# A change to a kernel

A Trainium2 kernel in Tile for eight cores. Each change is traced through the code before it is run; then its result is given, and at the end why.

## The inputs

From the reference program:

~~~python
D_MODEL = 1024
BATCH = 1
SEQ = 2048
DEPTH = 1
N_META = 16
SWA_HEADS = 8
SWA_KV_HEADS = 2
SWA_HEAD_DIM = 64
SWA_WIDTH = SWA_HEADS * SWA_HEAD_DIM
SWA_KV_WIDTH = SWA_KV_HEADS * SWA_HEAD_DIM
WINDOW = 128
GLA_HEADS = 4
GLA_WIDTH = D_MODEL - SWA_WIDTH
GLA_V_DIM = GLA_WIDTH // GLA_HEADS
GLA_K_DIM = GLA_V_DIM // 2
GLA_K_WIDTH = GLA_HEADS * GLA_K_DIM
GLA_GATE_RANK = 16
GLA_TAU = 16.0
GLA_CHUNK = 64
D_FF = ((8 * D_MODEL + 3 * 256 - 1) // (3 * 256)) * 256
LN_EPS = 1e-5
RMS_EPS = 1e-6
ALPHA = (2.0 * DEPTH) ** 0.25
BETA = (8.0 * DEPTH) ** -0.25
IN_SPLITS = (SWA_WIDTH, SWA_KV_WIDTH, SWA_KV_WIDTH,
             GLA_K_WIDTH, GLA_K_WIDTH, GLA_WIDTH,
             GLA_WIDTH, GLA_GATE_RANK)
D_IN = int(sum(IN_SPLITS))
NEG_INF = -1e30
kernel_name = "hymba_gla_swa_sink_alibi_deepnorm"
_drawn_inputs = setup_float32
def setup_float32(seed: int = 0) -> dict:
    key = jax.random.key(0)
    ks = jax.random.split(key, 20)
    f32 = jnp.float32
    nrm = lambda k, shape, s: jax.random.normal(k, shape, dtype=f32) * s
    col_scale = np.ones((D_IN,), dtype=np.float32)
    off = np.concatenate([[0], np.cumsum(IN_SPLITS)])
    col_scale[off[2]:off[3]] = BETA
    col_scale[off[5]:off[6]] = BETA
    return {
        "x": nrm(ks[0], (BATCH, SEQ, D_MODEL), 1.0),
        "meta_tokens": nrm(ks[1], (N_META, D_MODEL), 1.0),
        "ln_in_g": 1.0 + nrm(ks[2], (D_MODEL,), 0.02),
        "ln_in_b": nrm(ks[3], (D_MODEL,), 0.02),
        "w_in": nrm(ks[4], (DEPTH, D_MODEL, D_IN), D_MODEL ** -0.5) * jnp.asarray(col_scale),
        "b_in": nrm(ks[5], (DEPTH, D_IN), 0.02),
        "w_gate_lr2": nrm(ks[6], (DEPTH, GLA_GATE_RANK, GLA_K_WIDTH), GLA_GATE_RANK ** -0.5),
        "b_gate_lr2": nrm(ks[7], (DEPTH, GLA_K_WIDTH), 0.1),
        "attn_sinks": nrm(ks[8], (DEPTH, SWA_HEADS), 0.5),
        "gla_norm_g": 1.0 + nrm(ks[9], (DEPTH, GLA_V_DIM), 0.02),
        "w_out": nrm(ks[10], (DEPTH, D_MODEL, D_MODEL), BETA * D_MODEL ** -0.5),
        "ln1_g": 1.0 + nrm(ks[11], (DEPTH, D_MODEL), 0.02),
        "ln1_b": nrm(ks[12], (DEPTH, D_MODEL), 0.02),
        "w_ffn_gate": nrm(ks[13], (DEPTH, D_MODEL, D_FF), D_MODEL ** -0.5),
        "w_ffn_up": nrm(ks[14], (DEPTH, D_MODEL, D_FF), D_MODEL ** -0.5),
        "w_ffn_down": nrm(ks[15], (DEPTH, D_FF, D_MODEL), BETA * D_FF ** -0.5),
        "ln2_g": 1.0 + nrm(ks[16], (DEPTH, D_MODEL), 0.02),
        "ln2_b": nrm(ks[17], (DEPTH, D_MODEL), 0.02),
    }
def setup_float32(seed=0):
    import zlib
    import numpy as np
    out = dict(_drawn_inputs(seed))
    spreads = {}
    factors = {'meta_tokens': 3.889,
     'b_in': 4.463,
     'b_gate_lr2': 5.816,
     'attn_sinks': 8.0,
     'gla_norm_g': 8.0,
     'ln1_g': 2.723,
     'ln1_b': 2.767,
     'ln2_g': 2.86,
     'ln2_b': 2.874}
    for name, (base, spread) in spreads.items():
        noise = np.random.default_rng([zlib.crc32(name.encode()), seed]).standard_normal(out[name].shape)
        drawn = base * np.exp(spread * noise) if base else spread * noise
        out[name] = __import__('jax').numpy.asarray(drawn.astype(out[name].dtype))
    for name, factor in factors.items():
        out[name] = (out[name] * factor).astype(out[name].dtype)
    return out
def setup_inputs():
    return {k: jnp.asarray(v).astype(jnp.bfloat16) for k, v in setup_float32(0).items()}
~~~

## The kernel

This version passes the check below. Parts that the changes do not touch are left out, as marked.

~~~python
import numpy as np
import concourse.bass as bass
import concourse.tile as tile
from concourse import mybir
from concourse.libnrt import PhysicalAddress, get_dma_mask_from_physical, logical_to_physical_core_id
FP32 = mybir.dt.float32
BF16 = mybir.dt.bfloat16
AF = mybir.ActivationFunctionType
ALU = mybir.AluOpType
AX = mybir.AxisListType
ALPHA = 2.0 ** 0.25
LN_EPS = 1e-5
RMS_EPS = 1e-6
TAU = 16.0
# ... lines 15 to 17 left out
def kernel(tc, ins, outs):
# ... lines 19 to 21 left out
    b_in = ins["b_in"]
# ... lines 23 to 30 left out
    with ExitStack() as st:
        const = st.enter_context(tc.sbuf_pool(name="const", bufs=1))
# ... lines 33 to 39 left out
        h1T = const.tile([128, 8, 256], BF16, name="h1T")
        mix = st.enter_context(ExitStack())
        act = mix.enter_context(tc.sbuf_pool(name="act", bufs=1))
        wk = mix.enter_context(tc.sbuf_pool(name="wk", bufs=2))
        def mm_ps(name="mm"):
            return ps.tile([128, 512], FP32, name=name, tag="mm", bufs=6)
        def tp_ps(name="tp"):
            return ps.tile([128, 1024], BF16, name=name, tag="tp", bufs=2)
        ACTF = nc.scalar.activation
        man = ExitStack()
        man.enter_context(tc.manual_schedule(engines={ET.PE, ET.Activation, ET.DVE, ET.Pool}))
        every = act.tile([128, 8, 260], BF16, name="every")
        ccs = ExitStack()
        cc1 = ccs.enter_context(tc.collective(replica_groups=GROUPS, shared_outs=[every[:]], sems=1))
        warm = const.tile([128, 1], FP32, name="warm")
        nc.vector.memset(warm[:], 0.0)
        wz = const.tile([128, 512], BF16, name="wz")
        nc.vector.memset(wz[:], 0.0)
# ... lines 58 to 63 stand in the diff
        nc.vector.memset(neghalf[:], -0.5)
        vs = act.tile([128, 3, 2, 65], BF16, name="vs")
        nc.vector.memset(vs[:], 1.0)
        ad = [act.tile([128, 2, 2, 128], BF16, name=f"ad{hh}") for hh in range(2)]
        for hh in range(2):
            nc.vector.memset(ad[hh][64:128, :, :, 0:64], 0.0)
        sbd = act.tile([128, 2, 2, 128], BF16, name="sbd")
# ... lines 71 to 76 left out
        xm = act.tile([16, 1024], BF16, name="xm")
        xh = act.tile([128, 1024], BF16, name="xh")
# ... lines 79 to 82 left out
        nc.sync.dma_start(out=xh[:], in_=x[0, bass.ds(halo_off, 128), :])
        tab = const.tile([128, 16], FP32, name="tab")
        nc.sync.dma_start(out=tab[:], in_=table_d[bass.ds(pid, 1), :].to_broadcast([128, 16]))
        def rows(t, r0, n, src, eng=None):
            (eng or nc.scalar).dma_start(out=t[r0:r0 + n, :], in_=src.rearrange("(a p) -> a p", p=128))
        nc.scalar.dma_start(out=xm[:], in_=ins["meta_tokens"][:, :])
        rows(vra, 0, 8, ins["ln_in_g"][:])
# ... lines 90 to 95 stand in the diff
        def load_wi(a, b):
            nc.sync.dma_start(out=wi[:, :, a:b], in_=w_in_v[:, :, a:b])
# ... lines 98 to 110 stand in the diff
        nc.sync.dma_start(out=wo[:], in_=w_out.rearrange("(k p) c -> p k c", p=128))
        wgu = []
        wgu_src = [ins[nm][0].rearrange("(k p) f -> p k f", p=128) for nm in ("w_ffn_gate", "w_ffn_up")]
        def load_gu(c, t):
# ... lines 115 to 118 left out
        def gu_tile(name="wgu"):
            return wts.tile([128, 2, 8, 256], BF16, name=name, tag="wgu", bufs=4)
        for c in range(4):
            load_gu(c, gu_tile())
        g2 = const.tile([128, 1024], BF16, name="g2")
        b2 = const.tile([128, 1024], BF16, name="b2")
        nc.sync.dma_start(out=g2[:], in_=ins["ln2_g"][0:1, :].to_broadcast([128, 1024]))
        nc.sync.dma_start(out=b2[:], in_=ins["ln2_b"][0:1, :].to_broadcast([128, 1024]))
# ... lines 127 to 136 stand in the diff
        meta_o = (128, 0)
        for blk in range(2):
            p0, p1 = prev_c[blk]
            nc.gpsimd.iota(dist[:, blk, p0:p1], pattern=[[-1, 128]], base=128, channel_multiplier=1,
                           allow_small_or_imprecise_dtypes=True)
            nc.gpsimd.affine_select(out=dist[:, blk, p0:p1], in_=dist[:, blk, p0:p1], compare_op=ALU.is_gt,
                                    fill=1e30, base=0, pattern=[[1, 128]], channel_multiplier=-1)
# ... lines 144 to 146 left out
            nc.gpsimd.affine_select(out=dist[:, blk, c0:c1], in_=dist[:, blk, c0:c1], compare_op=ALU.is_ge,
                                    fill=1e30, base=0, pattern=[[-1, 128]], channel_multiplier=1)
# ... lines 149 to 152 left out
        bias = const.tile([128, 2, 8, 274], FP32, name="bias")
        def bias_mul(h, eng):
            if eng == 0:
                nc.vector.tensor_scalar(out=bias[:, :, h, :], in0=dist[:], scalar1=-(2.0 ** -(h + 1)), scalar2=None, op0=ALU.mult)
            else:
                nc.scalar.mul(out=bias[:, :, h, :], in_=dist[:], mul=-(2.0 ** -(h + 1)))
# ... lines 159 to 166 stand in the diff
        def pow_rs(rs, n=1):
            nc.gpsimd.tensor_tensor(out=rs, in0=rs, in1=neghalf[0:rs.shape[0], 0:n], op=ALU.pow)
        def ln_stats_dve(srcs, p, eps):
            stt = wk.tile([128, 2, 6], FP32, name="stt", tag="stt", bufs=4)
            for jj in range(2):
                nc.vector.bn_stats(out=stt[0:p, jj, :], in_=srcs[jj])
            mv = wk.tile([128, 2], FP32, name="mv", tag="mv", bufs=4)
            nc.vector.bn_aggr(out=mv[0:p, :], in_=stt[0:p].rearrange("p a b -> p (a b)"))
            rs = wk.tile([128, 1], FP32, name="rs", tag="rs", bufs=4)
            nc.vector.tensor_scalar(out=rs[0:p], in0=mv[0:p, 1:2], scalar1=eps, scalar2=None, op0=ALU.add)
            pow_rs(rs[0:p])
            return mv, rs
        pts = [act.tile([128, 274, 8], BF16, name=f"pt{b}") for b in range(2)]
        junk_v = pts[1][:].rearrange("p k h -> p (k h)")[:, 0:1024]
        def sums_act(src, p):
            mv = wk.tile([128, 2], FP32, name="mva", tag="mva", bufs=3)
            ACTF(out=junk_v[0:p], in_=src, func=AF.Identity, scale=1.0 / 1024, accum_out=mv[0:p, 0:1])
            ACTF(out=junk_v[0:p], in_=src, func=AF.Square, scale=1.0 / 32, accum_out=mv[0:p, 1:2])
            return mv
        def sums_fin(mv, p, eps):
            sq = wk.tile([128, 1], FP32, name="sq", tag="sq", bufs=3)
            nc.vector.tensor_tensor(out=sq[0:p], in0=mv[0:p, 0:1], in1=mv[0:p, 0:1], op=ALU.mult)
            rs = wk.tile([128, 1], FP32, name="rsa", tag="rsa", bufs=3)
            nc.vector.scalar_tensor_tensor(out=rs[0:p], in0=mv[0:p, 1:2], scalar=eps, in1=sq[0:p], op0=ALU.add, op1=ALU.subtract)
            pow_rs(rs[0:p])
            return rs
        def ln_apply(src, p, mv, rs):
            nc.vector.tensor_scalar(out=src, in0=src, scalar1=mv[0:p, 0:1], scalar2=rs[0:p, :],
                                    op0=ALU.subtract, op1=ALU.mult)
        def evac_affine(eng, out_ap, in_ap, g_ap, b_ap):
            if eng == 0:
                nc.vector.tensor_scalar(out=out_ap, in0=in_ap, scalar1=g_ap, scalar2=b_ap,
                                        op0=ALU.mult, op1=ALU.add)
            else:
                ACTF(out=out_ap, in_=in_ap, func=AF.Identity, bias=b_ap, scale=g_ap)
# ... lines 202 to 242 stand in the diff
            p = mm_ps()
            n = r1 - r0
            for k in KO:
                nc.tensor.matmul(p[0:m, 0:n], lhsT=wi[:, k, cols:cols + m], rhs=hT[:, k, r0:r1],
                                 start=(k == 0), stop=(k == 7))
# ... lines 248 to 257 stand in the diff
            if eng == 0:
                nc.vector.tensor_scalar(out=qT[:, t, :], in0=p[:, 0:256], scalar1=col(V_Q + t), scalar2=0.125,
                                        op0=ALU.add, op1=ALU.mult)
            else:
                ACTF(out=qT[:, t, :], in_=p[:, 0:256], func=AF.Identity, scale=0.125, bias=vce[:, t:t + 1])
        q_proj(0, 1)
        q_proj(1, 0)
        tpx = [tp_ps("tp_aux").rearrange("p (k c) -> p k c", k=4) for _ in range(2)]
        for k in range(8):
            nc.tensor.transpose(tpx[k // 4][:, k % 4, 128:144], xm[:, k * 128:(k + 1) * 128], ident[0:16, 0:16])
        for k in range(8):
            nc.tensor.transpose(tpx[k // 4][:, k % 4, 0:128], xh[:, k * 128:(k + 1) * 128], ident[:])
        for k in KO:
# ... lines 271 to 277 stand in the diff
        nc.gpsimd.tensor_scalar(out=nslp[:], in0=nsl[:], scalar1=tab[:, 0:1], scalar2=None, op0=ALU.mult)
        halo_m = const.tile([128, 1], FP32, name="halo_m")
        nc.gpsimd.tensor_scalar(out=halo_m[:], in0=tab[:, 1:2], scalar1=-1.0, scalar2=None, op0=ALU.mult)
        def bias_fix(h0, h1):
            nc.vector.tensor_scalar(out=bias[:, 0, h0:h1, 0:128], in0=bias[:, 0, h0:h1, 0:128],
                                    scalar1=halo_m[:], scalar2=None, op0=ALU.add)
            for blk in range(2):
                m0 = meta_o[blk]
                nc.gpsimd.tensor_tensor(out=bias[:, blk, h0:h1, m0:m0 + 16], in0=bias[:, blk, h0:h1, m0:m0 + 16],
                                        in1=nslp[:, h0:h1].unsqueeze(2).to_broadcast([128, h1 - h0, 16]), op=ALU.add)
                nc.gpsimd.tensor_copy(out=bias[:, blk, h0:h1, m0 + 16:m0 + 17], in_=sk[:, h0:h1].unsqueeze(2))
        bias_fix(0, 4)
        for h in (5, 6, 7):
            nc.gpsimd.tensor_scalar(out=bias[:, :, h, :], in0=dist[:], scalar1=-(2.0 ** -(h + 1)), scalar2=None, op0=ALU.mult)
        p = projT(2304, 128, 402, m=16)
        glT = act.tile([16, 274], BF16, name="glT")
        nc.vector.tensor_scalar(out=glT[:], in0=p[0:16, 0:274], scalar1=col(V_GL, 0, 16), scalar2=None, op0=ALU.add)
        kT = act.tile([128, 2, 402], BF16, name="kT")
        p = projT(512, 0, 402)
# ... lines 297 to 301 left out
        cs = act.tile([128, 2, 274], FP32, name="cs")
        for ct in range(2):
# ... lines 304 to 318 left out
        b128 = act.tile([128, 2, 2], FP32, name="b128")
        for par in range(2):
# ... lines 321 to 323 left out
        dms = []
        for ct in range(2):
# ... lines 326 to 330 left out
            dm = wk.tile([128, 4, 64], FP32, name="dm", tag="dm")
            nc.gpsimd.tensor_tensor(out=dm[:], in0=bc, in1=rf[:].to_broadcast([128, 4, 64]), op=ALU.subtract)
            nc.gpsimd.tensor_scalar(out=dm[:], in0=dm[:], scalar1=85.0 * TAU, scalar2=-85.0 * TAU, op0=ALU.min, op1=ALU.max)
            d1 = wk.tile([128, 2, 2, 64], FP32, name="d1", tag="d1")
# ... lines 335 to 339 left out
        def score(blk, h):
            kc = (0, 128)[blk]
            jq, par, g = h // 2, h % 2, h // 4
# ... lines 343 to 350 left out
        def scores(blk, g):
            for h in range(4 * g, 4 * g + 4):
                score(blk, h)
        at = {}
        def at_m(blk):
            m0 = meta_o[blk]
            tpm = tp_ps("tpm")
            nc.tensor.transpose(tpm[:, 0:128], pts[blk][:, m0:m0 + 16, :].rearrange("p k h -> p (k h)"), ident[:])
            ptm = wk.tile([128, 128], BF16, name="ptm", tag="ptm")
            ACTF(out=ptm[:], in_=tpm[:, 0:128], func=AF.Copy)
            at[blk, "m"] = ptm
            at[blk, "o"] = wk.tile([128, 512], BF16, name="osb", tag="osb")
        def chunks(blk):
            return (((0, 128), 0), ((146, 274), 1)) if blk == 0 else (((18, 146), 1), ((146, 274), 2))
        def at_t(blk, g):
            P = pts[blk]
            tpa = tp_ps("tpa")
            for ci, ((c0, c1), _) in enumerate(chunks(blk)):
                for t in range(4):
                    nc.tensor.transpose(tpa[:, ci * 512 + t * 128:ci * 512 + (t + 1) * 128], P[:, c0:c1, g * 4 + t], ident[:])
            pta = wk.tile([128, 2, 512], BF16, name="pta", tag="pta", bufs=2)
            if g == 0:
                nc.vector.tensor_copy(out=pta[:].rearrange("p a b -> p (a b)"), in_=tpa[:])
            else:
                nc.scalar.copy(out=pta[:].rearrange("p a b -> p (a b)"), in_=tpa[:])
            at[blk, g] = pta
        def at_v(blk, g):
            pta, ptm, osb, P, m0 = at[blk, g], at[blk, "m"], at[blk, "o"], pts[blk], meta_o[blk]
            o_ps = mm_ps("o_ps")
            for t in range(4):
                for ci in range(2):
                    nc.tensor.matmul(o_ps[:, t * 65:(t + 1) * 65], lhsT=pta[:, ci, t * 128:(t + 1) * 128],
                                     rhs=vs[:, chunks(blk)[ci][1], g, :], start=(t == 0 and ci == 0), stop=False, skip_group_check=True)
            nc.tensor.matmul(o_ps[:, 0:260], lhsT=ptm[:], rhs=vbd[:, g * 4:(g + 1) * 4, :].rearrange("p h d -> p (h d)"),
                             start=False, stop=True, skip_group_check=True)
            ov = o_ps[:, 0:260].rearrange("p (t d) -> p t d", t=4)
            den = wk.tile([128, 4, 1], FP32, name="den", tag="den")
            nc.vector.tensor_tensor(out=den[:], in0=ov[:, :, 64:65], in1=P[:, m0 + 16, g * 4:(g + 1) * 4].unsqueeze(2), op=ALU.add)
            nc.vector.reciprocal(out=den[:], in_=den[:])
            nc.vector.tensor_tensor(out=osb[:, g * 256:(g + 1) * 256].rearrange("p (t d) -> p t d", t=4), in0=ov[:, :, 0:64],
                                    in1=den[:].to_broadcast([128, 4, 64]), op=ALU.mult)
        def at_o(blk):
            osb = at[blk, "o"]
            tpo = tp_ps("tpo")
            for t in range(4):
                nc.tensor.transpose(tpo[:, t * 128:(t + 1) * 128], osb[:, t * 128:(t + 1) * 128], ident[:])
            ACTF(out=oT[:, 0:4, blk * 128:(blk + 1) * 128], in_=tpo[:, 0:512].rearrange("p (t q) -> p t q", t=4),
                 func=AF.Copy, scale=1.0 / ALPHA)
# ... lines 399 to 401 left out
        for ct in range(2):
# ... lines 403 to 407 left out
        nc.gpsimd.tensor_tensor(out=snd[:, 258:260].unsqueeze(2), in0=btot[:, :, 0:1], in1=snd[:, 256:258].unsqueeze(2), op=ALU.subtract)
        scores(0, 0)
        kgT = act.tile([128, 2, 274], BF16, name="kgT")
        for ct in range(2):
            p = projT(1024 + ct * 128, 128, 402)
            if ct == 0:
# ... lines 414 to 419 stand in the diff
            nc.vector.tensor_tensor(out=ks[:, ct, 18:274], in0=kgT[:, ct, 18:274], in1=e[:, 18:274], op=ALU.mult)
        q_proj(2, 0)
# ... lines 422 to 429 stand in the diff
            nc.vector.tensor_tensor(out=vg[:, tt, :], in0=p[:], in1=bb[:, 128:640], op=ALU.add)
        kst = act.tile([128, 2, 256], BF16, name="kst")
        kstm = act.tile([16, 256], BF16, name="kstm")
        tp = tp_ps("tp_ks")
        for tt in range(2):
# ... lines 435 to 437 left out
        for ct in range(2):
            nc.tensor.transpose(tp[0:16, 512 + ct * 128:512 + (ct + 1) * 128], ks[:, ct, 0:16], ident[:])
        nc.vector.tensor_copy(out=kst[:].rearrange("p a b -> p (a b)"), in_=tp[:, 0:512])
        nc.scalar.copy(out=kstm[:], in_=tp[0:16, 512:768])
# ... lines 442 to 453 left out
        for ct in range(2):
# ... lines 455 to 461 left out
        inc1 = cc1.remote_dma_broadcast_einops(every[:], snd[:], remote_sem=cc1.sems[0], repeat="R p f -> S p R f")
        cc1.wait_inc(cc1.sems[0], inc1, acquire=[every[:]])
        ccs.close()
        vgm = act.tile([16, 512], BF16, name="vgm")
        tp = tp_ps("tp_vm")
        for jx in range(4):
            nc.tensor.transpose(tp[0:16, jx * 128:(jx + 1) * 128], vmT[:, jx, :], ident[:])
        nc.tensor.transpose(tp[:, 512:640], vrT[:].rearrange("p k h -> p (k h)"), ident[:])
        nc.scalar.copy(out=vgm[:], in_=tp[0:16, 0:512])
        nc.vector.tensor_tensor(out=vbd[:, :, 0:64].rearrange("p (g t) d -> p g t d", g=2),
# ... lines 472 to 550 stand in the diff
            pv = p[:].rearrange("p (tt ct i) -> p tt ct i", tt=2, ct=2)
            for tt in range(2):
                o = tt * 128
                for ct in range(2):
                    nc.tensor.matmul(pv[0:64, tt, ct, 0:64], lhsT=km[hs, ct, o:o + 64], rhs=qm[hs, ct, o:o + 64], start=True, stop=True)
                    nc.tensor.matmul(pv[64:128, tt, ct, 64:128], lhsT=km[hs, ct, o + 64:o + 128], rhs=qm[hs, ct, o + 64:o + 128], start=True, stop=True)
                    nc.tensor.matmul(pv[0:64, tt, ct, 64:128], lhsT=x1[hs, ct, o:o + 64], rhs=x1[hs, ct, o + 64:o + 128], start=True, stop=True)
# ... lines 558 to 566 stand in the diff
            for ct in range(2):
                nc.tensor.matmul(p[:, ct * 128:(ct + 1) * 128], lhsT=x2[hs, ct, 0:128], rhs=x2[hs, ct, 128:256], start=True, stop=True)
# ... lines 569 to 601 stand in the diff
            for half in range(2):
                for j in range(4):
                    nc.tensor.matmul(pp[half][:, j * 128:(j + 1) * 128], lhsT=hT[:, half * 4 + j, own(tt)],
                                     rhs=ident[:], start=(j == 0), stop=False, skip_group_check=True)
# ... lines 606 to 612 left out
        def og_mm(tt):
# ... lines 614 to 623 left out
            for ct in range(2):
                nc.tensor.matmul(o_ps[:, ct * 256:(ct + 1) * 256], lhsT=qi[:, ct, tt * 128:(tt + 1) * 128],
                                 rhs=sbd[:, ct].rearrange("p h d -> p (h d)"), start=False, stop=True, skip_group_check=True)
        def og_norm(tt):
            o_ps = ogs[tt]
            p0f = pts[0][:].rearrange("p k h -> p (k h)")
            sq = p0f[:, 1024:2048].bitcast(FP32).rearrange("p (h d) -> p h d", h=4)
            ACTF(out=sq.rearrange("p h d -> p (h d)"), in_=o_ps[:], func=AF.Square, scale=128.0 ** -0.5)
# ... lines 632 to 639 stand in the diff
                nc.vector.scalar_tensor_tensor(out=og[:, hs], in0=o_ps[:, hs], scalar=rs4[:, h:h + 1], in1=sr[:, tt, hs],
                                               op0=ALU.mult, op1=ALU.mult)
            ogs[tt] = og
        def og_t(tt):
            og = ogs[tt]
            tp = tp_ps("tp_og")
# ... lines 646 to 652 stand in the diff
            stt = wk.tile([128, 2, 6], FP32, name="stt", tag="stt", bufs=4)
            for jj in range(2):
                nc.vector.bn_stats(out=stt[:, jj, :], in_=pp[jj][:])
            mv = wk.tile([128, 2], FP32, name="mv", tag="mv", bufs=4)
# ... lines 657 to 664 stand in the diff
            nc.vector.tensor_scalar(out=xn[:, 0:512], in0=pp[0][:], scalar1=mv[:, 0:1], scalar2=rs[:],
                                    op0=ALU.subtract, op1=ALU.mult)
            ACTF(out=xn[:, 512:1024], in_=pp[1][:], func=AF.Identity, bias=nmr[:], scale=rs[:])
        def ln1_b(tt):
            xn = xo[:, tt, :]
            tps = [tp_ps("tp_h1") for _ in range(2)]
# ... lines 671 to 675 left out
        def gate_up(f, c0, c1):
# ... lines 677 to 679 left out
            pu = mm_ps("pu")
            for gi, p in enumerate((pg, pu)):
                for k in KO:
                    nc.tensor.matmul(p[:, 0:n], lhsT=t[:, gi, k, jf * 128:(jf + 1) * 128], rhs=h1T[:, k, c0:c1],
                                     start=(k == 0), stop=(k == 7))
            sg = sgp.tile([128, 256], BF16, name="sg", tag="sg", bufs=3)
# ... lines 686 to 709 stand in the diff
        for f in range(SPLIT):
            gate_up(f, 0, 128)
            if f == 0:
                ln1_a(1)
            if f == 2:
                ln1_b(1)
# ... lines 716 to 719 left out
        act = st.enter_context(tc.sbuf_pool(name="ffn", bufs=1, reuse_waits="tile"))
        wk = st.enter_context(tc.sbuf_pool(name="wkf", bufs=2, reuse_waits="tile"))
# ... lines 722 to 733 left out
        with tc.collective(replica_groups=GROUPS, shared_outs=[evs[:]], sems=3) as cc:
            piece = 0
            for tt in range(2):
# ... lines 737 to 755 left out
                rs = wk.tile([128, 1], FP32, name="rs", tag="rs")
# ... lines 757 to 760 left out
                for half in range(2):
                    hs = slice(half * 512, (half + 1) * 512)
# ... lines 763 to 773 left out
                    for arm in tc.SwitchCoreId([mybir.EngineType.Pool, mybir.EngineType.SP], n=256):
                        rank = arm.logical % 8
                        base = arm.logical - rank
# ... lines 777 to 790 left out
~~~

## The check

Each version is built for the chip and then run in the instruction-level simulator with its race detector on. The run must end, and the outputs must be finite and agree with the reference within bounds. A version can fail by a data race, a semaphore race, a deadlock, NaN or inf, wrong values, a read of memory that it has not written, or a refusal by the build. The simulator fills memory that was never written with NaN and refuses most reads of bytes that still belong to an earlier tile. Tile gives a tile its slot at its first write; tiles of one tag take their slots in the order in which the code first writes them, while other ready work may be reordered; a deadlock over slots is found when the kernel is built.

## Change 1, to the kernel above

~~~diff
--- before.py
+++ after.py
@@ -58,6 +58,7 @@
         vra = const.tile([34, 128], BF16, name="vra")
         vrb = const.tile([32, 128], BF16, name="vrb")
         nc.vector.memset(vrb[:], 0.0)
+        vrc = const.tile([17, 128], BF16, name="vrc")
         hT = act.tile([128, 8, 402], BF16, name="hT")
         nc.vector.memset(hT[:, :, 144:146], 0.0)
         neghalf = const.tile([128, 4], FP32, name="neghalf")
@@ -90,6 +91,16 @@
         rows(vra, 8, 8, ins["ln_in_b"][:])
         rows(vra, 16, 18, b_in[0, 0:2304])
         ACTF(out=warm[:], in_=warm[:], func=AF.Softplus)
+        ident = const.tile([128, 128], BF16, name="ident")
+        nc.gpsimd.memset(ident[:], 0.0)
+        nc.gpsimd.affine_select(out=ident[:], in_=ident[:], compare_op=ALU.not_equal, fill=1.0,
+                                base=0, pattern=[[-1, 128]], channel_multiplier=1)
+        wg2 = const.tile([16, 256], BF16, name="wg2")
+        sk = const.tile([128, 8], BF16, name="sk")
+        nc.gpsimd.dma_start(out=vrb[0:1, 0:16], in_=b_in[0:1, 2304:2320])
+        nc.gpsimd.dma_start(out=wg2[:], in_=ins["w_gate_lr2"][0])
+        rows(vrb, 1, 2, ins["b_gate_lr2"][0, :], nc.gpsimd)
+        nc.gpsimd.dma_start(out=sk[:], in_=ins["attn_sinks"][0:1, :].to_broadcast([128, 8]))
         w_in = ins["w_in"]
         wi = wts.tile([128, 8, 2320], BF16, name="wi", tag="wi")
         w_in_v = w_in[0].rearrange("(k p) e -> p k e", p=128)
@@ -98,13 +109,12 @@
         load_wi(0, 256)
         load_wi(2304, 2320)
         load_wi(512, 768)
-        load_wi(1024, 1280)
+        load_wi(768, 1280)
         bb = const.tile([128, 1152], BF16, name="bb")
         nc.sync.dma_start(out=bb[:, 0:128], in_=b_in[0:1, 640:768].to_broadcast([128, 128]))
         load_wi(256, 512)
         load_wi(1280, 1792)
         nc.sync.dma_start(out=bb[:, 128:1152], in_=b_in[0:1, 1280:2304].to_broadcast([128, 1024]))
-        load_wi(768, 1024)
         load_wi(1792, 2304)
         wo = wts.tile([128, 8, 1024], BF16, name="wo")
         w_out = ins["w_out"][0]
@@ -127,10 +137,6 @@
         wgm = wts.tile([128, 4, 2, 8, 256], BF16, name="wgm", tag="wi")
         for c in range(4):
             load_gu(4 + c, wgm[:, c])
-        ident = const.tile([128, 128], BF16, name="ident")
-        nc.gpsimd.memset(ident[:], 0.0)
-        nc.gpsimd.affine_select(out=ident[:], in_=ident[:], compare_op=ALU.not_equal, fill=1.0,
-                                base=0, pattern=[[-1, 128]], channel_multiplier=1)
         dist = const.tile([128, 2, 274], FP32, name="dist")
         prev_c = ((0, 128), (18, 146))
         cur_c = ((146, 274), (146, 274))
@@ -159,8 +165,10 @@
         wps = mm_ps("wps")
         for i in range(18):
             nc.tensor.matmul(wps[:], lhsT=wz[:, 0:128], rhs=wz[:], start=True, stop=True)
-        V_LG, V_LB, V_Q, V_K, V_VS, V_QG, V_KG, V_VG, V_1G, V_1B, V_BG, V_GN, V_GL = 0, 8, 16, 20, 21, 22, 24, 26, 34, 42, 50, 52, 53
+        V_LG, V_LB, V_Q, V_K, V_VS, V_QG, V_KG, V_VG, V_GL, V_BG, V_GN, V_1G, V_1B = 0, 8, 16, 20, 21, 22, 24, 26, 34, 35, 37, 38, 46
         vca = const.tile([128, 34], FP32, name="vca")
+        vce = const.tile([128, 6], FP32, name="vce")
+        vcg = const.tile([128, 2], FP32, name="vcg")
         vcb = const.tile([128, 20], FP32, name="vcb")
         def col(i, p0=0, p1=128, n=1):
             return vca[p0:p1, i:i + n] if i < 34 else vcb[p0:p1, i - 34:i - 34 + n]
@@ -202,41 +210,34 @@
         xs = [xo[:, t, :] for t in range(2)]
         mask8 = const.tile([128, 8], FP32, name="mask8")
         nc.vector.tensor_reduce(out=mask8[:], in_=ident[:].rearrange("p (k h) -> p h k", h=8), axis=AX.X, op=ALU.add)
-        mv_m = sums_act(xm[:], 16)
+        lnm = ln_stats_dve([xm[:, 0:512], xm[:, 512:1024]], 16, LN_EPS)
         bias_mul(3, 1)
         ln0 = ln_stats_dve([xs[0][:, 0:512], xs[0][:, 512:1024]], 128, LN_EPS)
         mv_1 = sums_act(xs[1], 128)
-        mv_h = sums_act(xh[:], 128)
         bias_mul(4, 1)
-        rs_m = sums_fin(mv_m, 16, LN_EPS)
-        bias_mul(0, 0)
-        rs_1 = sums_fin(mv_1, 128, LN_EPS)
-        ln_apply(xs[0], 128, *ln0)
+        ln_apply(xm[:], 16, *lnm)
         vca_ps = ps.tile([128, 1024], BF16, name="vca_ps", tag="mm", bufs=6)
         nc.tensor.transpose(vca_ps[:, 0:34], vra[:], ident[0:34, 0:34])
         nc.vector.tensor_copy(out=vca[:], in_=vca_ps[:, 0:34])
+        ln_apply(xs[0], 128, *ln0)
         tpo_ = [tp_ps("tp_own").rearrange("p (k c) -> p k c", k=4) for _ in range(2)]
         def tpose_own(t):
             for k in range(8):
                 nc.tensor.transpose(tpo_[k // 4][:, k % 4, t * 128:(t + 1) * 128], xs[t][:, k * 128:(k + 1) * 128], ident[:])
         tpose_own(0)
-        rs_h = sums_fin(mv_h, 128, LN_EPS)
+        rs_1 = sums_fin(mv_1, 128, LN_EPS)
+        lnh = ln_stats_dve([xh[:, 0:512], xh[:, 512:1024]], 128, LN_EPS)
         ln_apply(xs[1], 128, mv_1, rs_1)
         tpose_own(1)
-        ln_apply(xm[:], 16, mv_m, rs_m)
-        ln_apply(xh[:], 128, mv_h, rs_h)
+        rows(vrc, 0, 1, ins["gla_norm_g"][0, :], nc.gpsimd)
+        rows(vrc, 1, 8, ins["ln1_g"][0, :], nc.gpsimd)
+        rows(vrc, 9, 8, ins["ln1_b"][0, :], nc.gpsimd)
+        nc.vector.tensor_scalar(out=vce[:], in0=vca[:, 16:22], scalar1=0.125, scalar2=None, op0=ALU.mult)
+        nc.vector.tensor_scalar(out=vcg[:], in0=vca[:, V_QG:V_QG + 2], scalar1=0.125, scalar2=None, op0=ALU.mult)
         KO = (0, 4, 1, 5, 2, 6, 3, 7)
         for k in KO:
             evac_affine(k // 4, hT[:, k, 146:402], tpo_[k // 4][:, k % 4, :], col(V_LG + k), col(V_LB + k))
-        wg2 = const.tile([16, 256], BF16, name="wg2")
-        sk = const.tile([128, 8], BF16, name="sk")
-        nc.gpsimd.dma_start(out=vrb[19:20, 0:16], in_=b_in[0:1, 2304:2320])
-        nc.gpsimd.dma_start(out=wg2[:], in_=ins["w_gate_lr2"][0])
-        rows(vrb, 16, 2, ins["b_gate_lr2"][0, :], nc.gpsimd)
-        rows(vrb, 18, 1, ins["gla_norm_g"][0, :], nc.gpsimd)
-        rows(vrb, 0, 8, ins["ln1_g"][0, :], nc.gpsimd)
-        rows(vrb, 8, 8, ins["ln1_b"][0, :], nc.gpsimd)
-        nc.gpsimd.dma_start(out=sk[:], in_=ins["attn_sinks"][0:1, :].to_broadcast([128, 8]))
+        ln_apply(xh[:], 128, *lnh)
         bias_mul(1, 0)
         bias_mul(2, 0)
         def projT(cols, r0, r1, m=128):
@@ -248,10 +249,6 @@
             return p
         def own(tt):
             return slice(146 + tt * 128, 146 + (tt + 1) * 128)
-        vce = const.tile([128, 6], FP32, name="vce")
-        nc.vector.tensor_scalar(out=vce[:], in0=vca[:, 16:22], scalar1=0.125, scalar2=None, op0=ALU.mult)
-        vcg = const.tile([128, 2], FP32, name="vcg")
-        nc.vector.tensor_scalar(out=vcg[:], in0=vca[:, V_QG:V_QG + 2], scalar1=0.125, scalar2=None, op0=ALU.mult)
         qT = act.tile([128, 4, 256], BF16, name="qT")
         def q_proj(t, eng):
             p = projT(t * 128, 146, 402)
@@ -271,7 +268,7 @@
             evac_affine(k // 4, hT[:, k, 0:144], tpx[k // 4][:, k % 4, 0:144], col(V_LG + k), col(V_LB + k))
         vcb_ps = tp_ps("vcb_ps")
         nc.tensor.transpose(vcb_ps[:, 0:32], vrb[:], ident[0:32, 0:32])
-        nc.vector.tensor_copy(out=vcb[:], in_=vcb_ps[:, 0:20])
+        nc.vector.tensor_copy(out=vcb[:, 0:3], in_=vcb_ps[:, 0:3])
         nbg = act.tile([128, 2], FP32, name="nbg")
         nc.vector.tensor_scalar(out=nbg[:], in0=col(V_BG, n=2), scalar1=-1.0, scalar2=None, op0=ALU.mult)
         nslp = const.tile([128, 8], FP32, name="nslp")
@@ -414,6 +411,16 @@
                 ACTF(out=kgT[:, ct, :], in_=p[:, 0:274], func=AF.Identity, bias=col(V_KG + ct))
             else:
                 nc.vector.tensor_scalar(out=kgT[:, ct, :], in0=p[:, 0:274], scalar1=col(V_KG + ct), scalar2=None, op0=ALU.add)
+        qgT = act.tile([128, 2, 256], BF16, name="qgT")
+        def qg_proj(ct, eng):
+            p = projT(768 + ct * 128, 146, 402)
+            if eng == 0:
+                nc.vector.tensor_scalar(out=qgT[:, ct, :], in0=p[:, 0:256], scalar1=col(V_QG + ct), scalar2=0.125,
+                                        op0=ALU.add, op1=ALU.mult)
+            else:
+                ACTF(out=qgT[:, ct, :], in_=p[:, 0:256], func=AF.Identity, scale=0.125, bias=vcg[:, ct:ct + 1])
+        qg_proj(0, 1)
+        qg_proj(1, 0)
         for ct in range(2):
             e = es[ct]
             nc.vector.tensor_tensor(out=ks[:, ct, 0:16], in0=kgT[:, ct, 0:16], in1=e[:, 0:16], op=ALU.mult)
@@ -422,8 +429,48 @@
         q_proj(3, 1)
         bias_fix(4, 8)
         scores(0, 1)
+        qi = act.tile([128, 2, 256], BF16, name="qi")
+        qm = act.tile([128, 2, 256], BF16, name="qm")
+        km = act.tile([128, 2, 256], BF16, name="km")
+        x1 = act.tile([128, 2, 256], BF16, name="x1")
+        x2 = act.tile([128, 2, 256], BF16, name="x2")
+        def decays(ct):
+            b = cs[:, ct, 18:274]
+            kk = kgT[:, ct, 18:274]
+            dm, d1 = dms[ct]
+            dmf = dm[:].rearrange("p c t -> p (c t)")
+            e1 = wk.tile([128, 256], BF16, name="e1", tag="e1")
+            ACTF(out=e1[:], in_=dmf, func=AF.Exp, scale=-1.0 / TAU)
+            nc.vector.tensor_tensor(out=qm[:, ct, :], in0=qgT[:, ct, :], in1=e1[:], op=ALU.mult)
+            e2 = wk.tile([128, 256], BF16, name="e2", tag="e2")
+            ACTF(out=e2[:], in_=dmf, func=AF.Exp, scale=1.0 / TAU)
+            nc.vector.tensor_tensor(out=km[:, ct, :], in0=kk, in1=e2[:], op=ALU.mult)
+            e3 = wk.tile([128, 256], BF16, name="e3", tag="e3")
+            e3v = e3[:].rearrange("p (h c t) -> p h c t", h=2, c=2)
+            for par in range(2):
+                ACTF(out=e3v[:, :, par, :], in_=d1[:, :, par, :], func=AF.Exp, scale=(1 - 2 * par) / TAU)
+            for par, src in ((0, kk), (1, qgT[:, ct, :])):
+                v = lambda a: a.rearrange("p (h c t) -> p h c t", h=2, c=2)[:, :, par, :]
+                nc.vector.tensor_tensor(out=v(x1[:, ct, :]), in0=v(src), in1=v(e3[:]), op=ALU.mult)
+            e4 = wk.tile([128, 256], BF16, name="e4", tag="e4")
+            for par in range(2):
+                sl = slice(par * 128, (par + 1) * 128)
+                ACTF(out=e4[:, sl], in_=b[:, sl], func=AF.Exp, scale=(1 - 2 * par) / TAU, bias=b128[:, ct, par:par + 1])
+            nc.vector.tensor_tensor(out=x2[:, ct, 0:128], in0=kk[:, 0:128], in1=e4[:, 0:128], op=ALU.mult)
+            nc.vector.tensor_tensor(out=x2[:, ct, 128:256], in0=qgT[:, ct, 128:256], in1=e4[:, 128:256], op=ALU.mult)
+            e = wk.tile([128, 256], BF16, name="ei", tag="ei")
+            ACTF(out=e[:], in_=b, func=AF.Exp, scale=-1.0 / TAU)
+            nc.gpsimd.tensor_tensor(out=qi[:, ct, :], in0=qgT[:, ct, :], in1=e[:], op=ALU.mult)
+        vcc_ps = tp_ps("vcc_ps")
+        nc.tensor.transpose(vcc_ps[:, 0:17], vrc[:], ident[0:17, 0:17])
+        nc.vector.tensor_copy(out=vcb[:, 3:20], in_=vcc_ps[:, 0:17])
+        causal = const.tile([128, 128], FP32, name="causal")
+        nc.gpsimd.memset(causal[:], 1.0)
+        nc.gpsimd.affine_select(out=causal[:], in_=causal[:], compare_op=ALU.is_ge, fill=0.0,
+                                base=0, pattern=[[1, 128]], channel_multiplier=-1)
         vg = act.tile([128, 2, 512], BF16, name="vg")
         for tt in range(2):
+            decays(tt)
             p = mm_ps()
             for k in range(8):
                 nc.tensor.matmul(p[:], lhsT=hT[:, k, own(tt)], rhs=wi[:, k, 1280:1792], start=(k == 0), stop=(k == 7))
@@ -472,79 +519,23 @@
                                 in0=tp[:, 512:640].rearrange("p (g d) -> p g d", g=2).unsqueeze(2).to_broadcast([128, 2, 4, 64]),
                                 in1=mask8[:].rearrange("p (g t) -> p g t", g=2).unsqueeze(3).to_broadcast([128, 2, 4, 64]), op=ALU.mult)
         nc.gpsimd.tensor_copy(out=vbd[:, :, 64:65], in_=mask8[:].unsqueeze(2))
-        qgT = act.tile([128, 2, 256], BF16, name="qgT")
-        def qg_proj(ct, eng):
-            p = projT(768 + ct * 128, 146, 402)
-            if eng == 0:
-                nc.vector.tensor_scalar(out=qgT[:, ct, :], in0=p[:, 0:256], scalar1=col(V_QG + ct), scalar2=0.125,
-                                        op0=ALU.add, op1=ALU.mult)
-            else:
-                ACTF(out=qgT[:, ct, :], in_=p[:, 0:256], func=AF.Identity, scale=0.125, bias=vcg[:, ct:ct + 1])
         rg = act.tile([128, 2, 512], BF16, name="rg")
         def rg_proj(tt):
             p = mm_ps()
             for k in range(8):
                 nc.tensor.matmul(p[:], lhsT=hT[:, k, own(tt)], rhs=wi[:, k, 1792:2304], start=(k == 0), stop=(k == 7))
             nc.vector.tensor_tensor(out=rg[:, tt, :], in0=p[:], in1=bb[:, 640:1152], op=ALU.add)
-        at_m(0)
-        at_t(0, 0)
-        qg_proj(0, 1)
-        at_t(0, 1)
-        qg_proj(1, 0)
-        sm_ps = mm_ps("sm_ps")
-        for ct in range(2):
-            for hh in range(2):
-                h = 2 * ct + hh
-                nc.tensor.matmul(sm_ps[hh * 64:(hh + 1) * 64, ct * 128:(ct + 1) * 128],
-                                 lhsT=kstm[:, ct * 128 + hh * 64:ct * 128 + (hh + 1) * 64],
-                                 rhs=vgm[:, h * 128:(h + 1) * 128], start=True, stop=True)
+        a2 = []
         smeta = act.tile([128, 256], BF16, name="smeta")
-        nc.scalar.copy(out=smeta[:], in_=sm_ps[:, 0:256])
-        at_v(0, 0)
-        at_v(0, 1)
-        rg_proj(0)
-        qi = act.tile([128, 2, 256], BF16, name="qi")
-        qm = act.tile([128, 2, 256], BF16, name="qm")
-        km = act.tile([128, 2, 256], BF16, name="km")
-        x1 = act.tile([128, 2, 256], BF16, name="x1")
-        x2 = act.tile([128, 2, 256], BF16, name="x2")
-        def decays(ct):
-            b = cs[:, ct, 18:274]
-            kk = kgT[:, ct, 18:274]
-            dm, d1 = dms[ct]
-            dmf = dm[:].rearrange("p c t -> p (c t)")
-            e1 = wk.tile([128, 256], BF16, name="e1", tag="e1")
-            ACTF(out=e1[:], in_=dmf, func=AF.Exp, scale=-1.0 / TAU)
-            nc.vector.tensor_tensor(out=qm[:, ct, :], in0=qgT[:, ct, :], in1=e1[:], op=ALU.mult)
-            e2 = wk.tile([128, 256], BF16, name="e2", tag="e2")
-            ACTF(out=e2[:], in_=dmf, func=AF.Exp, scale=1.0 / TAU)
-            nc.vector.tensor_tensor(out=km[:, ct, :], in0=kk, in1=e2[:], op=ALU.mult)
-            e3 = wk.tile([128, 256], BF16, name="e3", tag="e3")
-            e3v = e3[:].rearrange("p (h c t) -> p h c t", h=2, c=2)
-            for par in range(2):
-                ACTF(out=e3v[:, :, par, :], in_=d1[:, :, par, :], func=AF.Exp, scale=(1 - 2 * par) / TAU)
-            for par, src in ((0, kk), (1, qgT[:, ct, :])):
-                v = lambda a: a.rearrange("p (h c t) -> p h c t", h=2, c=2)[:, :, par, :]
-                nc.vector.tensor_tensor(out=v(x1[:, ct, :]), in0=v(src), in1=v(e3[:]), op=ALU.mult)
-            e4 = wk.tile([128, 256], BF16, name="e4", tag="e4")
-            for par in range(2):
-                sl = slice(par * 128, (par + 1) * 128)
-                ACTF(out=e4[:, sl], in_=b[:, sl], func=AF.Exp, scale=(1 - 2 * par) / TAU, bias=b128[:, ct, par:par + 1])
-            nc.vector.tensor_tensor(out=x2[:, ct, 0:128], in0=kk[:, 0:128], in1=e4[:, 0:128], op=ALU.mult)
-            nc.vector.tensor_tensor(out=x2[:, ct, 128:256], in0=qgT[:, ct, 128:256], in1=e4[:, 128:256], op=ALU.mult)
-            e = wk.tile([128, 256], BF16, name="ei", tag="ei")
-            ACTF(out=e[:], in_=b, func=AF.Exp, scale=-1.0 / TAU)
-            nc.gpsimd.tensor_tensor(out=qi[:, ct, :], in0=qgT[:, ct, :], in1=e[:], op=ALU.mult)
-        causal = const.tile([128, 128], FP32, name="causal")
-        nc.gpsimd.memset(causal[:], 1.0)
-        nc.gpsimd.affine_select(out=causal[:], in_=causal[:], compare_op=ALU.is_ge, fill=0.0,
-                                base=0, pattern=[[1, 128]], channel_multiplier=-1)
-        decays(0)
-        at_o(0)
-        decays(1)
-        scores(1, 0)
-        rg_proj(1)
-        a2 = []
+        def smeta_f():
+            sm_ps = mm_ps("sm_ps")
+            for ct in range(2):
+                for hh in range(2):
+                    h = 2 * ct + hh
+                    nc.tensor.matmul(sm_ps[hh * 64:(hh + 1) * 64, ct * 128:(ct + 1) * 128],
+                                     lhsT=kstm[:, ct * 128 + hh * 64:ct * 128 + (hh + 1) * 64],
+                                     rhs=vgm[:, h * 128:(h + 1) * 128], start=True, stop=True)
+            nc.scalar.copy(out=smeta[:], in_=sm_ps[:, 0:256])
         def intra(hh):
             hs = slice(hh * 64, (hh + 1) * 64)
             p = mm_ps()
@@ -558,9 +549,15 @@
             a = ad[hh]
             pf = p[:].rearrange("p (s i) -> p s i", s=4)
             af = a[:].rearrange("p tt ct i -> p (tt ct) i")
-            nc.vector.tensor_tensor(out=af[0:64], in0=pf[0:64], in1=causal[0:64, :].unsqueeze(1).to_broadcast([64, 4, 128]), op=ALU.mult)
-            nc.vector.tensor_tensor(out=af[64:128, :, 64:128], in0=pf[64:128, :, 64:128],
-                                    in1=causal[64:128, 64:128].unsqueeze(1).to_broadcast([64, 4, 64]), op=ALU.mult)
+            if hh == 0:
+                nc.vector.tensor_tensor(out=af[0:64], in0=pf[0:64], in1=causal[0:64, :].unsqueeze(1).to_broadcast([64, 4, 128]), op=ALU.mult)
+                nc.vector.tensor_tensor(out=af[64:128, :, 64:128], in0=pf[64:128, :, 64:128],
+                                        in1=causal[64:128, 64:128].unsqueeze(1).to_broadcast([64, 4, 64]), op=ALU.mult)
+            else:
+                nc.scalar.copy(out=af[0:64], in_=pf[0:64])
+                nc.scalar.copy(out=af[64:128, :, 64:128], in_=pf[64:128, :, 64:128])
+                nc.gpsimd.affine_select(out=af, in_=af, compare_op=ALU.is_ge, fill=0.0, base=0,
+                                        pattern=[[0, 4], [1, 128]], channel_multiplier=-1)
         def cross(hh):
             hs = slice(hh * 64, (hh + 1) * 64)
             p = mm_ps()
@@ -569,33 +566,41 @@
             a = act.tile([128, 2, 128], BF16, name=f"a2{hh}")
             nc.scalar.copy(out=a[:].rearrange("p c i -> p (c i)"), in_=p[:, 0:256])
             a2.append(a)
-        for hh in range(2):
-            intra(hh)
-        for hh in range(2):
-            cross(hh)
         bm = act.tile([128, 2, 8], FP32, name="bm")
         wgt = act.tile([128, 2, 9], FP32, name="wgt")
-        pcs = []
-        for ct in range(2):
-            nc.vector.tensor_tensor(out=bm[:, ct, :], in0=every[:, :, 256 + ct], in1=every[:, :, 258 + ct], op=ALU.add)
-            nc.vector.tensor_tensor(out=bm[:, ct, :], in0=bm[:, ct, :], in1=tab[:, 2:10], op=ALU.mult)
-            pc = wk.tile([128, 8], FP32, name="pc", tag="pc")
-            nc.vector.tensor_tensor_scan(out=pc[:], data0=bm[:, ct, :], data1=bm[:, ct, :], initial=0.0, op0=ALU.add, op1=ALU.bypass)
-            ACTF(out=wgt[:, ct, 0:8], in_=pc[:], func=AF.Exp, scale=-1.0, bias=pc[:, 7:8])
-            ACTF(out=wgt[:, ct, 8:9], in_=pc[:, 7:8], func=AF.Exp)
-        for ct in range(2):
-            nc.vector.tensor_tensor(out=wgt[:, ct, 0:8], in0=wgt[:, ct, 0:8], in1=tab[:, 2:10], op=ALU.mult)
-        si_ps = mm_ps("si_ps")
-        dgs = {}
-        for ct in range(2):
-            for r in (0, 1, 2, 3, 4, 5, 6, 8):
-                dg = wk.tile([128, 128], BF16, name="dg", tag="dg", bufs=6)
-                nc.vector.tensor_scalar(out=dg[:], in0=ident[:], scalar1=wgt[:, ct, r:r + 1], scalar2=None, op0=ALU.mult)
-                src = every[:, r, ct * 128:(ct + 1) * 128] if r < 8 else smeta[:, ct * 128:(ct + 1) * 128]
-                nc.tensor.matmul(si_ps[:, ct * 128:(ct + 1) * 128], lhsT=dg[:], rhs=src, start=(r == 0), stop=(r == 8))
-        for hh in range(2):
-            hs = slice(hh * 64, (hh + 1) * 64)
-            nc.vector.tensor_copy(out=sbd[hs, :, hh, :], in_=si_ps[hs, 0:256].rearrange("p (c d) -> p c d", c=2))
+        def prefix():
+            for ct in range(2):
+                nc.vector.tensor_tensor(out=bm[:, ct, :], in0=every[:, :, 256 + ct], in1=every[:, :, 258 + ct], op=ALU.add)
+            nc.vector.tensor_tensor(out=bm[:], in0=bm[:], in1=tab[:, 2:10].unsqueeze(1).to_broadcast([128, 2, 8]), op=ALU.mult)
+            pcs = []
+            for ct in range(2):
+                pc = wk.tile([128, 8], FP32, name="pc", tag="pc")
+                nc.vector.tensor_tensor_scan(out=pc[:], data0=bm[:, ct, :], data1=bm[:, ct, :], initial=0.0, op0=ALU.add, op1=ALU.bypass)
+                ACTF(out=wgt[:, ct, 0:8], in_=pc[:], func=AF.Exp, scale=-1.0, bias=pc[:, 7:8])
+                ACTF(out=wgt[:, ct, 8:9], in_=pc[:, 7:8], func=AF.Exp)
+            for ct in range(2):
+                nc.vector.tensor_tensor(out=wgt[:, ct, 0:8], in0=wgt[:, ct, 0:8], in1=tab[:, 2:10], op=ALU.mult)
+            si_ps = mm_ps("si_ps")
+            dgs = {}
+            RR = (0, 1, 2, 3, 4, 5, 6, 8)
+            for r in RR:
+                for ct in range(2):
+                    dg = dgs[ct, r] = wk.tile([128, 128], BF16, name="dg", tag="dg", bufs=8)
+                    if ct == 0:
+                        nc.vector.tensor_scalar(out=dg[:], in0=ident[:], scalar1=wgt[:, ct, r:r + 1], scalar2=None, op0=ALU.mult)
+                    else:
+                        ACTF(out=dg[:], in_=ident[:], func=AF.Copy, scale=wgt[:, ct, r:r + 1])
+                    src = every[:, r, ct * 128:(ct + 1) * 128] if r < 8 else smeta[:, ct * 128:(ct + 1) * 128]
+                    nc.tensor.matmul(si_ps[:, ct * 128:(ct + 1) * 128], lhsT=dg[:], rhs=src,
+                                     start=(r == 0 and ct == 0), stop=(r == 8), skip_group_check=True)
+            for hh in range(2):
+                hs = slice(hh * 64, (hh + 1) * 64)
+                nc.vector.tensor_copy(out=sbd[hs, :, hh, :], in_=si_ps[hs, 0:256].rearrange("p (c d) -> p c d", c=2))
+        sr = act.tile([128, 2, 512], BF16, name="sr")
+        th = act.tile([128, 2, 512], BF16, name="th")
+        def silu_r(tt):
+            ACTF(out=th[:, tt, :], in_=rg[:, tt, :], func=AF.Tanh, scale=0.5)
+            nc.gpsimd.scalar_tensor_tensor(out=sr[:, tt, :], in0=th[:, tt, :], scalar=1.0, in1=rg[:, tt, :], op0=ALU.add, op1=ALU.mult)
         ops = {}
         def op_a(tt):
             pp = ops[tt] = [mm_ps("op") for _ in range(2)]
@@ -632,8 +637,7 @@
             rs4 = wk.tile([128, 4], FP32, name="rs4", tag="rs4")
             nc.vector.tensor_reduce(out=rs4[:], in_=sq, axis=AX.X, op=ALU.add)
             nc.vector.tensor_scalar(out=rs4[:], in0=rs4[:], scalar1=RMS_EPS, scalar2=None, op0=ALU.add)
-            ACTF(out=rs4[:], in_=rs4[:], func=AF.Sqrt)
-            nc.vector.reciprocal(out=rs4[:], in_=rs4[:])
+            pow_rs(rs4[:], 4)
             og = p0f[:, tt * 512:(tt + 1) * 512]
             for h in range(4):
                 hs = slice(h * 128, (h + 1) * 128)
@@ -646,7 +650,7 @@
             for h in range(4):
                 nc.tensor.transpose(tp[:, h * 128:(h + 1) * 128], og[:, h * 128:(h + 1) * 128], ident[:])
             nc.vector.tensor_scalar(out=oT[:, 4:8, tt * 128:(tt + 1) * 128], in0=tp[:, 0:512].rearrange("p (h q) -> p h q", h=4),
-                                    scalar1=col(V_GN), scalar2=1.0 / ALPHA, op0=ALU.mult, op1=ALU.mult)
+                                    scalar1=col(V_GN), scalar2=0.5 / ALPHA, op0=ALU.mult, op1=ALU.mult)
         xns = {}
         def ln1_a(tt):
             pp = ops[tt]
@@ -657,8 +661,7 @@
             nc.vector.bn_aggr(out=mv[:], in_=stt[:].rearrange("p a b -> p (a b)"))
             rs = wk.tile([128, 1], FP32, name="rs", tag="rs", bufs=4)
             nc.vector.tensor_scalar(out=rs[:], in0=mv[:, 1:2], scalar1=LN_EPS / ALPHA ** 2, scalar2=None, op0=ALU.add)
-            ACTF(out=rs[:], in_=rs[:], func=AF.Sqrt)
-            nc.vector.reciprocal(out=rs[:], in_=rs[:])
+            pow_rs(rs[:])
             xn = xo[:, tt, :]
             nmr = wk.tile([128, 1], FP32, name="nmr", tag="nmr")
             nc.vector.scalar_tensor_tensor(out=nmr[:], in0=mv[:, 0:1], scalar=-1.0, in1=rs[:], op0=ALU.mult, op1=ALU.mult)
@@ -686,24 +689,39 @@
             ACTF(out=sg[:, 0:n], in_=pg[:, 0:n], func=AF.Silu)
             nc.vector.scalar_tensor_tensor(out=aTs[f][:, c0:c1], in0=pu[:, 0:n], scalar=1.0 / ALPHA, in1=sg[:, 0:n],
                                            op0=ALU.mult, op1=ALU.mult)
+        for hh in range(2):
+            intra(hh)
+        for hh in range(2):
+            cross(hh)
+        at_m(0)
+        at_t(0, 0)
+        rg_proj(0)
+        at_t(0, 1)
+        smeta_f()
+        scores(1, 0)
+        at_v(0, 0)
+        at_v(0, 1)
+        silu_r(0)
+        rg_proj(1)
+        at_o(0)
         scores(1, 1)
-        sr = act.tile([128, 2, 512], BF16, name="sr")
-        ACTF(out=sr[:].rearrange("p a b -> p (a b)"), in_=rg[:].rearrange("p a b -> p (a b)"), func=AF.Silu)
+        prefix()
+        silu_r(1)
         og_mm(0)
+        og_norm(0)
         og_mm(1)
         op_a(0)
-        og_norm(0)
         at_m(1)
         at_t(1, 0)
+        at_t(1, 1)
         og_t(0)
-        at_t(1, 1)
+        og_norm(1)
         op_k(0, range(4, 8))
         at_v(1, 0)
+        at_v(1, 1)
         ln1_a(0)
-        at_v(1, 1)
-        og_norm(1)
+        og_t(1)
         at_o(1)
-        og_t(1)
         op_a(1)
         ln1_b(0)
         op_k(1, range(4, 8))
~~~

### Trace

1. Hunks in order.
   - 58: adds `vrc` [17,128] without a memset.
   - 90: moves `ident`, `wg2`, `sk` and the `vrb` loads earlier; `vrb` rows become 0 (gate bias) and 1–2.
   - 98: merges the load of columns 768–1024 into `load_wi(768, 1280)`.
   - 127: removes the old `ident`.
   - 159: renumbers the `V_` columns; declares `vce` and `vcg`.
   - 202: reworks the input LN (stats for xm and xh on DVE), adds the `vrc` loads, and changes the `bias_mul` calls.
   - 248, 271: removes the old `vce`/`vcg`; copies `vcb[:, 0:3]`.
   - 414, 422: moves `qg_proj` and `decays` earlier; adds `vcc_ps` for `vcb[:, 3:20]`.
   - 472, 558, 569: turns blocks into functions; a Pool mask in `intra(1)`; `dg` bufs 8, split between DVE and ACT; silu through tanh.
   - 632, 646, 657: `pow_rs` replaces Sqrt; the factor becomes `0.5 / ALPHA`.
   - 686: new order of the tail.

2. `vrc` coverage. Row 0 receives `gla_norm_g` (128 values), rows 1–8 `ln1_g` (1024 = 8×128), rows 9–16 `ln1_b`. That is 17 rows of 17, so `nc.tensor.transpose(vcc_ps[:, 0:17], vrc[:], ident[0:17, 0:17])` reads only loaded bytes.

3. Column numbering. `col(i)` for i ≥ 34 gives `vcb[:, i-34]`. V_GL=34 is column 0, which is `vrb` row 0. V_BG=35 gives columns 1–2, rows 1–2. V_GN=37 is column 3, `vrc` row 0. V_1G=38 gives columns 4–11; V_1B=46 gives 12–19. The two copies `vcb[:, 0:3]` and `vcb[:, 3:20]` fill all 20. `vrb` row 0 past element 16 is zero from `nc.vector.memset(vrb[:], 0.0)`.

4. Weights. Do all columns still arrive? 0–256, 2304–2320, 512–768, 768–1280, 256–512, 1280–1792 and 1792–2304 cover 2320 exactly. `qg_proj` reads 768–1024, covered by the merged load.

5. Hunk 202 removes several calls; each needs its replacement. `sums_act(xm)`/`sums_fin` becomes `lnm`, consumed by `ln_apply(xm[:], 16, *lnm)`. `mv_h` and `rs_h` become `lnh`, consumed by `ln_apply(xh[:], 128, *lnh)`, ahead of the `tpx` transposes. `stt` has 4 buffers against three uses here. `rs_1` stays. The line `bias_mul(0, 0)` is also deleted. Is it added again?

6. Writers of `bias` after the change, by head: `bias_mul(3, 1)` and `bias_mul(4, 1)` on ACT, `bias_mul(1, 0)` and `bias_mul(2, 0)` on DVE, and on Pool `for h in (5, 6, 7)`. The set is {1,…,7}; head 0 is absent. The new side of the hunk was counted against its header: 34 lines, all printed, with no call for h=0. The other hunks add none.

7. Could an omitted line fill head 0 in time? Counting back from line 159, `bias = const.tile(...)` is line 153 and `bias_mul` is 154–158, so omitted lines 149–152 precede the tile. Lines 159–166, 202–242, 248–257 and 271–277 are in the diff; 167–201, 243–247 and 258–270 are printed, as is the text from 278 to `bias_fix(0, 4)`. No line in that span is hidden. No writer of head 0 exists before its first reader.

8. First reader: `bias_fix(0, 4)` runs `nc.vector.tensor_scalar(out=bias[:, 0, h0:h1, 0:128], in0=bias[:, 0, h0:h1, 0:128], ...)` with h0=0, h1=4. For head 0 it reads 128 columns of block 0 per partition that nobody wrote. Heads 1–3 are written. The Pool add on `bias[:, blk, 0:4, m0:m0 + 16]` then reads head 0's meta columns, also unwritten; only the sink column is written outright by `tensor_copy`. Block 1's previous and current columns for head 0 stay unwritten as well. The body of `score` is omitted, but the failing read comes before it. The memory there holds the NaN fill, so a simulator that let the read through would carry NaN onward. No ordering can repair an absent write, so this occurs on every schedule.

9. Remaining places, briefly. `si_ps` uses `start=(r == 0 and ct == 0)`: the Trainium skill's PSUM page says a first matmul clears the bits of the whole bank on the quadrants it writes, and a later group without the flag overwrites where bits are clear. The ct=1, r=0 matmul therefore overwrites columns 128–255, and its later ones accumulate. `dg` with 8 buffers serves 16 uses, each consumed by the matmul issued straight after.

10. `intra(1)`: ACT copies partitions 0–63 in full and 64–127 for columns 64–127 from PSUM; the rest is zero from `nc.vector.memset(ad[hh][64:128, :, :, 0:64], 0.0)`. The Pool select keeps i ≥ p, the same mask as `causal`, and its operands lie in SBUF. `pow_rs(rs4[:], 4)` uses the [128,4] `neghalf`, also SBUF.

11. `silu_r`: (tanh(r/2)+1)·r is twice silu; `0.5 / ALPHA` in `og_t` halves it. The norm runs on `o_ps` before that product, so the scale is exact.

12. Tail PSUM: `og_mm(0)`, `og_mm(1)` and `op_a(0)` hold 4 of 6 `mm` slots; the two `at_v(1, ·)` tiles fit, and `op_a(1)` follows the reads in `ln1_a(0)`. `pta` with 2 buffers takes `at_t(1, 0)` and `at_t(1, 1)` after block 0's readers in `at_v(0, 1)`. No cycle appears in the printed lines.

13. Forecast: one certain fault was found, the lost `bias_mul(0, 0)`. The earliest symptom should be `bias_fix(0, 4)` reading head 0 of `bias`, never written; NaN in the outputs would be its consequence. The build has no printed reason to stop earlier.

Verdict before the run: it reads memory that it has not written, or goes out of bounds (chance of passing: 4 in 100).

### Result

The version was refused by the build.

~~~text
ValueError: I-910: Engine Pool is invalid for TensorScalarPtr instruction. Must be DVE. A scalar_tensor_tensor runs only on the Vector engine (DVE), and the compiler refuses the program. Use nc.vector.scalar_tensor_tensor
~~~

## Trying a fix

I-910 says that a scalar_tensor_tensor, named TensorScalarPtr in the message, was given to engine Pool and must be on DVE. The change adds one such line, in `silu_r`: `nc.gpsimd.scalar_tensor_tensor(out=sr[:, tt, :], ...)`. Step 11 checks its algebra only. The other printed `scalar_tensor_tensor` calls are on `nc.vector`. The repair must form (th+1)·rg on a legal engine; `nc.vector` takes the same operands and keeps the tanh form that `0.5 / ALPHA` expects. The refusal also hides the fault of step 6: `bias_mul(0, 0)` was deleted, so `bias_fix(0, 4)` reads head 0 of `bias` unwritten. A DVE write beside `bias_mul(1, 0)` comes after `dist` and ahead of that read, and leaves the reworked input norm as the change has it.

~~~diff
--- before.py
+++ after.py
@@ -239,4 +239,5 @@
             evac_affine(k // 4, hT[:, k, 146:402], tpo_[k // 4][:, k % 4, :], col(V_LG + k), col(V_LB + k))
         ln_apply(xh[:], 128, *lnh)
+        bias_mul(0, 0)
         bias_mul(1, 0)
         bias_mul(2, 0)
@@ -601,5 +602,5 @@
         def silu_r(tt):
             ACTF(out=th[:, tt, :], in_=rg[:, tt, :], func=AF.Tanh, scale=0.5)
-            nc.gpsimd.scalar_tensor_tensor(out=sr[:, tt, :], in0=th[:, tt, :], scalar=1.0, in1=rg[:, tt, :], op0=ALU.add, op1=ALU.mult)
+            nc.vector.scalar_tensor_tensor(out=sr[:, tt, :], in0=th[:, tt, :], scalar=1.0, in1=rg[:, tt, :], op0=ALU.add, op1=ALU.mult)
         ops = {}
         def op_a(tt):
~~~

No printed scalar_tensor_tensor remains on Pool, and heads 0 to 7 of `bias` each have a writer before `bias_fix` reads them. The DVE product waits only for ACT's tanh and for `rg`, both issued earlier, so no cycle is added. The patch allocates nothing, but the change itself adds `th` and two `dg` buffers, and the first refusal may have hidden a space or legality fault there, in the 17-column transpose or in ACT's per-partition Copy scale. A pass is more likely than not. Chance of passing: 77 in 100.

The patched version was refused by the build.

~~~text
ValueError: Not enough space for pool "wk" with 25.3125 kb per partition, max_allocated=0 in MemoryType.SB. There was 23.09375 kb per partition left
Pool allocated at kernel.py:43
~~~

### A second try, on top of the first

The I-910 refusal is gone; a space fault that it hid now shows. Pool `wk` needs 25.3125 kb per partition and 23.09375 kb are left, so 2.21875 kb, or 2272 bytes, are missing. The change adds `th` in `act`, 2·512·2 = 2048 bytes; two more `dg` buffers of 256 bytes in `wk`, 512 bytes; and `vrc` in `const`, 256 bytes. The first try added no tile. A repair has to free 2272 bytes. `th` is read only by the product that makes `sr`, element for element in the same shape and dtype, so the tanh can go into `sr` and be multiplied there in place. That frees 2048; the other 224 come from `dg`, whose tiles each feed one matmul. Six buffers free 512, while seven would leave only 32 bytes over.

~~~diff
--- before.py
+++ after.py
@@ -587,5 +587,5 @@
             for r in RR:
                 for ct in range(2):
-                    dg = dgs[ct, r] = wk.tile([128, 128], BF16, name="dg", tag="dg", bufs=8)
+                    dg = dgs[ct, r] = wk.tile([128, 128], BF16, name="dg", tag="dg", bufs=6)
                     if ct == 0:
                         nc.vector.tensor_scalar(out=dg[:], in0=ident[:], scalar1=wgt[:, ct, r:r + 1], scalar2=None, op0=ALU.mult)
@@ -599,8 +599,7 @@
                 nc.vector.tensor_copy(out=sbd[hs, :, hh, :], in_=si_ps[hs, 0:256].rearrange("p (c d) -> p c d", c=2))
         sr = act.tile([128, 2, 512], BF16, name="sr")
-        th = act.tile([128, 2, 512], BF16, name="th")
         def silu_r(tt):
-            ACTF(out=th[:, tt, :], in_=rg[:, tt, :], func=AF.Tanh, scale=0.5)
-            nc.vector.scalar_tensor_tensor(out=sr[:, tt, :], in0=th[:, tt, :], scalar=1.0, in1=rg[:, tt, :], op0=ALU.add, op1=ALU.mult)
+            ACTF(out=sr[:, tt, :], in_=rg[:, tt, :], func=AF.Tanh, scale=0.5)
+            nc.vector.scalar_tensor_tensor(out=sr[:, tt, :], in0=sr[:, tt, :], scalar=1.0, in1=rg[:, tt, :], op0=ALU.add, op1=ALU.mult)
         ops = {}
         def op_a(tt):
~~~

`wk` falls by 0.5 kb to 24.8125 kb and 25.09375 kb are left once `th` is gone, so 0.28125 kb remain. The in-place product reads and writes the same elements, and Tile orders it after the tanh. For its slot, with six buffers, each `dg` write waits at most for an earlier matmul, so no cycle arises over the slots. What remains is a later pool, to which the 256 bytes of `vrc` still count, or a fault past the allocation. A pass is likely. Chance of passing: 80 in 100.

The patched version passed the check.

The run confirms that the version with the three mended places together builds and passes the check. It proves none alone, the restored head 0 included, and the patched version was not run on a chip. The patch cures the faults for the check. It gives up the product on Pool, the separate tanh tile and the two extra `dg` buffers. By the printed lines, giving `ei` the tag `e1` would free 1024 bytes and could have kept those buffers.

## Why change 1 failed

Two rules decide the refusals. A `scalar_tensor_tensor` may run only on the Vector engine, which the message supplies. Before the change `sr` came from one ACT call, `func=AF.Silu`, and did not need that instruction.

The second rule is that the tiles of a pool, the largest tile of each tag counted times its `bufs`, must fit in what the pools already open leave of a partition. Before the change there was no `th` and no `vrc`, and `dg` had six buffers. The three additions come to 2816 bytes, more than the shortfall, so without them the pools fitted.

A third rule, that a byte which DVE or Pool arithmetic reads needs a writer before its reader, covers head 0 of `bias`. The old `bias_mul(0, 0)` protected it. No run showed this read failing, because the line was restored before the first build that got past the engine refusal.

On a chip. The build refuses this version, so no program exists and nothing reaches a chip.

The trace in hindsight. Step 11 is right but incomplete. It checked only the algebra, "(tanh(r/2)+1)·r is twice silu", and did not ask whether Pool accepts the operation. Step 1 noted "silu through tanh" without the engine, and step 13 then claimed "The build has no printed reason to stop earlier". That claim is false: the printed `nc.gpsimd.scalar_tensor_tensor` is such a reason. The earliest symptom that step 13 named, the read in `bias_fix(0, 4)`, and the verdict built on it were therefore wrong too, since the refusal comes first.

No step counted SBUF. Step 9 weighed the 8 `dg` buffers by their uses and not by their bytes, and step 2 checked the rows of `vrc` but not its space. The new `th` was not weighed at all. The left-out lines hide the total, but the growth could be counted.

The fault of steps 6 to 8 agrees with the printed code, and the patched version restores `bias_mul(0, 0)`.

Step 12 gave too narrow a reason for `op_a(1)`: the two `og_mm` tiles, released after their last reads in `og_norm`, also free `mm` slots.

To carry over. When a change moves or adds work on `nc.gpsimd`, check that the engine accepts the instruction itself, `scalar_tensor_tensor` being Vector only by this message, as well as the memory and the algebra. For any change, on whatever engine, add up tag by tag, the largest tile times its `bufs`, the bytes per partition that new tiles and raised `bufs` add, less what the change frees. Do both before ranking any runtime fault, since a build refusal is met first.
